# Final RMSNorm tail: how squares, gain multiplies, row scaling and output stores are split over ScalarE, VectorE and the DMA queues

A Trainium2 kernel in raw Bass, reviewed for correctness before it was run.

## The reference

~~~python
import jax, jax.numpy as jnp
from jax import lax
import numpy as np
D_MODEL = 1024
BATCH = 1
SEQ = 256
DEPTH = 2
CHUNK = 64
Q_BLOCK = 128
CONV_WIDTH = 1024
CONV_GROUPS = 16
CONV_K = 3
MLA_HEADS = 16
QK_NOPE = 64
QK_ROPE = 32
V_DIM = 64
Q_LORA = 256
KV_LORA = 128
ROPE_THETA = 10000.0
N_BRANCH = 2
D_FF_DENSE = 2816
N_EXPERTS = 8
TOP_K = 2
D_FF_EXPERT = 1792
N_DENSE = (DEPTH + 1) // 2
N_MOE = DEPTH // 2
EPS = 1e-6
IN_SIZES = (CONV_WIDTH, CONV_WIDTH, CONV_WIDTH, Q_LORA, KV_LORA + QK_ROPE, N_BRANCH * D_MODEL)
IN_COLS = sum(IN_SIZES)
kernel_name = "hybrid_shortconv_mla_moe_trunk"
def rmsnorm(x, g):
    xf = x.astype(jnp.float32)
    inv = lax.rsqrt(jnp.mean(xf * xf, axis=-1, keepdims=True) + EPS)
    return (xf * inv).astype(x.dtype) * g
def rope_tables(positions):
    inv_freq = ROPE_THETA ** (-jnp.arange(0, QK_ROPE, 2, dtype=jnp.float32) / QK_ROPE)
    ang = positions.astype(jnp.float32)[..., None] * inv_freq
    return jnp.cos(ang), jnp.sin(ang)
def apply_rope(t, cos, sin):
    t1, t2 = jnp.split(t, 2, axis=-1)
    cos = cos.astype(t.dtype)
    sin = sin.astype(t.dtype)
    return jnp.concatenate([t1 * cos - t2 * sin, t1 * sin + t2 * cos], axis=-1)
def short_conv_mixer(gate_b, gate_c, u, conv_w, w_out):
    z = gate_c * u
    z = lax.conv_general_dilated(
        z, conv_w.astype(z.dtype), window_strides=(1,), padding=[(CONV_K - 1, 0)],
        dimension_numbers=("NWC", "WIO", "NWC"), feature_group_count=CONV_WIDTH)
    return (gate_b * z) @ w_out
def chunk_causal_attention(q_nope, q_rope, k_nope, k_rope, v):
    B, S, H, _ = q_nope.shape
    n_blk = S // Q_BLOCK
    scale = (QK_NOPE + QK_ROPE) ** -0.5
    k_chunk = jnp.arange(S) // CHUNK
    def to_blocks(t):
        return jnp.moveaxis(t.reshape((B, n_blk, Q_BLOCK) + t.shape[2:]), 1, 0)
    def one_block(args):
        blk, qn, qr = args
        s = (jnp.einsum("bqhd,bkhd->bhqk", qn, k_nope).astype(jnp.float32)
             + jnp.einsum("bqhr,bkr->bhqk", qr, k_rope).astype(jnp.float32)) * scale
        q_chunk = (blk * Q_BLOCK + jnp.arange(Q_BLOCK)) // CHUNK
        mask = k_chunk[None, :] <= q_chunk[:, None]
        s = jnp.where(mask[None, None], s, -jnp.inf)
        p = jax.nn.softmax(s, axis=-1).astype(v.dtype)
        return jnp.einsum("bhqk,bkhd->bqhd", p, v)
    o = lax.map(one_block, (jnp.arange(n_blk), to_blocks(q_nope), to_blocks(q_rope)))
    return jnp.moveaxis(o, 0, 1).reshape(B, S, H, V_DIM)
def mla_mixer(c_q, c_kv_full, cos, sin, g_q, g_kv, w_uq, w_ukv, w_o):
    B, S, _ = c_q.shape
    c_q = rmsnorm(c_q, g_q)
    q = (c_q @ w_uq).reshape(B, S, MLA_HEADS, QK_NOPE + QK_ROPE)
    q_nope = q[..., :QK_NOPE]
    q_rope = apply_rope(q[..., QK_NOPE:], cos[:, :, None, :], sin[:, :, None, :])
    c_kv = rmsnorm(c_kv_full[..., :KV_LORA], g_kv)
    k_rope = apply_rope(c_kv_full[..., KV_LORA:], cos, sin)
    kv = (c_kv @ w_ukv).reshape(B, S, MLA_HEADS, QK_NOPE + V_DIM)
    k_nope = kv[..., :QK_NOPE]
    v = kv[..., QK_NOPE:]
    o = chunk_causal_attention(q_nope, q_rope, k_nope, k_rope, v)
    return o.reshape(B, S, MLA_HEADS * V_DIM) @ w_o
def swiglu(t, w_gate, w_up, w_down):
    return (jax.nn.silu(t @ w_gate) * (t @ w_up)) @ w_down
def moe_swiglu(x, w_router, w_gate, w_up, w_down):
    B, S, D = x.shape
    t = x.reshape(B * S, D)
    logits = (t @ w_router).astype(jnp.float32)
    top_vals, top_idx = lax.top_k(logits, TOP_K)
    top_w = jax.nn.softmax(top_vals, axis=-1)
    gates = jnp.sum(jax.nn.one_hot(top_idx, N_EXPERTS, dtype=jnp.float32) * top_w[..., None], axis=1)
    out = jnp.zeros_like(t)
    for e in range(N_EXPERTS):
        out = out + gates[:, e:e + 1].astype(t.dtype) * swiglu(t, w_gate[e], w_up[e], w_down[e])
    return out.reshape(B, S, D)
def setup_inputs(seed: int = 0) -> dict:
    key = jax.random.key(seed)
    ks = jax.random.split(key, 32)
    def nrm(k, shape, fan_in):
        return jax.random.normal(k, shape, jnp.float32) * (fan_in ** -0.5)
    def gain(k, shape):
        return 1.0 + 0.05 * jax.random.normal(k, shape, jnp.float32)
    x = jax.random.normal(ks[0], (BATCH, SEQ, D_MODEL), jnp.float32)
    offset = jax.random.randint(ks[1], (BATCH,), 0, 64, dtype=jnp.int32) * CHUNK
    positions = offset[:, None] + jnp.arange(SEQ, dtype=jnp.int32)[None, :]
    H = MLA_HEADS
    return {
        "x": x,
        "positions": positions,
        "norm_mix": gain(ks[2], (DEPTH, D_MODEL)),
        "w_in": nrm(ks[3], (DEPTH, D_MODEL, IN_COLS), D_MODEL),
        "b_gate": 0.02 * jax.random.normal(ks[4], (DEPTH, N_BRANCH * D_MODEL), jnp.float32),
        "conv_w": nrm(ks[5], (DEPTH, CONV_K, 1, CONV_WIDTH), CONV_K),
        "w_conv_out": nrm(ks[6], (DEPTH, CONV_WIDTH, D_MODEL), CONV_WIDTH),
        "norm_q": gain(ks[7], (DEPTH, Q_LORA)),
        "norm_kv": gain(ks[8], (DEPTH, KV_LORA)),
        "w_uq": nrm(ks[9], (DEPTH, Q_LORA, H * (QK_NOPE + QK_ROPE)), Q_LORA),
        "w_ukv": nrm(ks[10], (DEPTH, KV_LORA, H * (QK_NOPE + V_DIM)), KV_LORA),
        "w_attn_out": nrm(ks[11], (DEPTH, H * V_DIM, D_MODEL), H * V_DIM),
        "w_mix_out": nrm(ks[12], (DEPTH, D_MODEL, D_MODEL), D_MODEL),
        "norm_ffn": gain(ks[13], (DEPTH, D_MODEL)),
        "dense_w_gate": nrm(ks[14], (N_DENSE, D_MODEL, D_FF_DENSE), D_MODEL),
        "dense_w_up": nrm(ks[15], (N_DENSE, D_MODEL, D_FF_DENSE), D_MODEL),
        "dense_w_down": nrm(ks[16], (N_DENSE, D_FF_DENSE, D_MODEL), D_FF_DENSE),
        "router_w": nrm(ks[17], (N_MOE, D_MODEL, N_EXPERTS), D_MODEL),
        "moe_w_gate": nrm(ks[18], (N_MOE, N_EXPERTS, D_MODEL, D_FF_EXPERT), D_MODEL),
        "moe_w_up": nrm(ks[19], (N_MOE, N_EXPERTS, D_MODEL, D_FF_EXPERT), D_MODEL),
        "moe_w_down": nrm(ks[20], (N_MOE, N_EXPERTS, D_FF_EXPERT, D_MODEL), D_FF_EXPERT),
        "norm_final": gain(ks[21], (D_MODEL,)),
    }
def reference(x, positions, norm_mix, w_in, b_gate, conv_w, w_conv_out, norm_q, norm_kv,
              w_uq, w_ukv, w_attn_out, w_mix_out, norm_ffn, dense_w_gate, dense_w_up,
              dense_w_down, router_w, moe_w_gate, moe_w_up, moe_w_down, norm_final):
    cos, sin = rope_tables(positions)
    split_at = [int(v) for v in np.cumsum(IN_SIZES)[:-1]]
    h = x
    for layer in range(DEPTH):
        xn = rmsnorm(h, norm_mix[layer])
        proj = xn @ w_in[layer]
        gate_b, gate_c, u, c_q, c_kv_full, gate_logits = jnp.split(proj, split_at, axis=-1)
        y_a = short_conv_mixer(gate_b, gate_c, u, conv_w[layer], w_conv_out[layer])
        y_b = mla_mixer(c_q, c_kv_full, cos, sin, norm_q[layer], norm_kv[layer],
                        w_uq[layer], w_ukv[layer], w_attn_out[layer])
        g_a, g_b = jnp.split(jax.nn.sigmoid(gate_logits + b_gate[layer]), N_BRANCH, axis=-1)
        h = h + (g_a * y_a + g_b * y_b) @ w_mix_out[layer]
        xn = rmsnorm(h, norm_ffn[layer])
        i = layer // 2
        if layer % 2 == 0:
            f = swiglu(xn, dense_w_gate[i], dense_w_up[i], dense_w_down[i])
        else:
            f = moe_swiglu(xn, router_w[i], moe_w_gate[i], moe_w_up[i], moe_w_down[i])
        h = h + f
    return rmsnorm(h, norm_final)
_drawn_inputs = setup_inputs
def setup_inputs(seed=0):
    import zlib
    import numpy as np
    out = dict(_drawn_inputs(seed))
    spreads = {}
    factors = {'norm_q': 2.828, 'norm_kv': 3.466}
    for name, (base, spread) in spreads.items():
        noise = np.random.default_rng([zlib.crc32(name.encode()), seed]).standard_normal(out[name].shape)
        drawn = base * np.exp(spread * noise) if base else spread * noise
        out[name] = __import__('jax').numpy.asarray(drawn.astype(out[name].dtype))
    for name, factor in factors.items():
        out[name] = (out[name] * factor).astype(out[name].dtype)
    return out
~~~

## The kernel before

This version passed the check below.

Parts that the change does not touch are left out, as marked.

~~~python
from contextlib import ExitStack
import concourse.bass as bass
import numpy as np
from concourse import mybir
F32 = mybir.dt.float32
F32R = mybir.dt.float32r
I32 = mybir.dt.int32
U32 = mybir.dt.uint32
ACT = mybir.ActivationFunctionType
ALU = mybir.AluOpType
AX = mybir.AxisListType.X
ds = bass.ds
P = 128
D = 1024
KC = D // P
S = 256
NT = S // P
DEPTH = 2
CHUNK = 64
CONV_K = 3
HEADS, NOPE, ROPE, VD = 16, 64, 32, 64
QK = NOPE + ROPE
RH = ROPE // 2
Q_LORA, KV_LORA = 256, 128
LAT = Q_LORA + KV_LORA + ROPE
LC = (Q_LORA + KV_LORA) // P
F_DENSE, F_EXPERT, EXPERTS = 2816, 1792, 8
EPS = 1e-6
THETA = 10000.0
SCALE = float(QK) ** -0.5
MASKED = -1e30
NB = 512
HB = 256
HC = HB // P
SLOT = 2048
G_CHUNKS = ((0, 3), (3, 3), (6, 2))
COL_B, COL_C, COL_U, COL_LAT, COL_G = 0, D, 2 * D, 3 * D, 3 * D + LAT
BLK_LAT, BLK_CU, BLK_B, BLK_GATE0, BLK_UQ, BLK_UKV, BLK_CONV, BLK_GATE, BLK_CONV1, BLK_ATT, BLK_MIX, MIXER = (
    0, 1, 5, 7, 8, 9, 10, 11, 14, 15, 17, 19)
DENSE = F_DENSE // HB
MIX = (0, MIXER + DENSE)
FFN = (MIXER, 2 * MIXER + DENSE)
SLAB_SIZES = tuple(n * NB for _, n in G_CHUNKS)
LAT_SIZES = tuple(n * LAT for _, n in G_CHUNKS)
UQ_SIZES = (2 * NB,) * 3
UKV_SIZES = (2 * NB, NB, NB)
FFN_SIZES = (SLOT,) * 3
# ... lines 48 to 60 left out
GRANULE_AHEAD = {6 * g + s: (BLK_GATE + g + 1, j) for g in range(2) for s, j in ((2, 0), (4, 1), (6, 2))}
# ... lines 62 to 64 left out
GATE_BLK = (BLK_GATE0, BLK_GATE, BLK_GATE + 1, BLK_GATE + 2)
GATE_PAIR = (PAIR_GATE0, PAIR_GATE, PAIR_GATE + 1, PAIR_GATE + 2)
GATE_SLOTS = 6
HALF = F_EXPERT // 2
HN, HK = HALF // 2, HALF // P
FIRST_KEY = 4096.0
GU_N = 2 * KC
STEPS = 2 * EXPERTS
ROUNDS = 3
RAW_SLOTS, W_SLOTS, SLOT_W = 12, 8, 1024
GRANULES = [(r, k, n) for r in range(ROUNDS) for k in range(STEPS + 1) for n in range(GU_N + HK)
            if (k < STEPS if n < GU_N else k > 0)]
SEQ = {g: i for i, g in enumerate(GRANULES)}
PER_ROUND = len(GRANULES) // ROUNDS
def granule_width(n):
    return HALF if n < GU_N else D
PAIRS_E = EXPERTS // 2
SMALL = P // 2
LARGE_AT = ((0, 0), (1, 1), (3, 0))
SMALL_AT = ((0, 1), (1, 0), (2, 0), (2, 1), (3, 1))
LARGE = len(LARGE_AT)
RANKED_AT = LARGE_AT + SMALL_AT
# ... lines 87 to 90 left out
SMALL_STEPS = [k for k in range(STEPS) if is_small(k)]
def small_steps(r, k):
    return len(SMALL_STEPS) * r + SMALL_STEPS.index(k)
SPLITS = []
for i in range(0, len(GRANULES), 2):
    SPLITS += [(i, 2)] if granule_width(GRANULES[i][2]) == granule_width(GRANULES[i + 1][2]) else [(i, 1), (i + 1, 1)]
SPLIT_OF = {i + x: m for m, (i, n) in enumerate(SPLITS) for x in range(n)}
def slot_history(slots):
    return [i - slots if i >= slots else None for i in range(len(GRANULES))]
H_SLOTS = (2, 3, 4, 5)
def h_slots_read(r, slots):
    return SPLIT_OF[max(i for i in range(PER_ROUND * r, PER_ROUND * (r + 1)) if (i + RAW_SLOTS // 2) % RAW_SLOTS in slots)] + 1
RAW_BEFORE, W_BEFORE = slot_history(RAW_SLOTS), slot_history(W_SLOTS)
BETWEEN = {(STEPS - 1, 20): ("hidden", STEPS - 1, 0)}
# ... lines 105 to 120 left out
BETWEEN_ORDER = [BETWEEN[at] for at in sorted(BETWEEN)]
TURN = {what: i for i, what in enumerate(BETWEEN_ORDER)}
def build_trunk(nc, x, positions, norm_mix, w_in, b_gate, conv_w, w_conv_out, norm_q, norm_kv, w_uq, w_ukv,
# ... lines 124 to 126 left out
    with ctx:
# ... lines 128 to 141 left out
        def sem(name):
            return ctx.enter_context(nc.semaphore(name))
# ... lines 144 to 158 left out
        COL_LAT_GAIN, COL_NORM = DEPTH * CONV_K * KC, DEPTH * (CONV_K * KC + LC)
        NCOL = COL_NORM + 2 * DEPTH * KC
# ... lines 161 to 222 left out
        bank = [ctx.enter_context(nc.psum_tensor(f"bank{i}", [P, NB], F32)) for i in range(8)]
        B_QK, B_S, B_PT, B_O = 4, 5, 6, 7
        B_T = 4
        T_FIRST, T_MIXER1 = (0, 1, 2, 3, 6, 7, 0, 1), (6, 7, 6, 7)
        B_LAT, B_LT = 4, 6
# ... lines 228 to 265 left out
        B_GU, B_HT = 4, 6
        B_X, B_Y, B_GATE, B_UP = (2, 3), (0, 1), (4, 5), (6, 7)
        B_XHI, B_XLO = (4, 5, 6, 7), (2, 3, 0, 1)
        B_BACK = (4, 5, 6, 7)
        OUTS = 1 + PAIRS - 2
# ... lines 271 to 275 left out
        def wait_residual(eng, N):
# ... lines 277 to 282 left out
            else:
                eng.wait_ge(h_new, (4, 4 + 4 * PAIRS_E)[N // 2 - 1])
        def tap_col(L, n, c):
            at_col = (L * CONV_K + n) * KC + c
# ... lines 287 to 290 left out
        FIRST = [(c, j, c - c0) for j, (c0, n) in enumerate(G_CHUNKS) for c in range(c0, c0 + n)]
        LAST_OF = {c0 + n - 1: j for j, (c0, n) in enumerate(G_CHUNKS)}
# ... lines 293 to 337 left out
        def wait_x_read(eng, r, what):
# ... lines 339 to 347 left out
            elif kind == "gate":
                eng.wait_ge(gate_in, PAIRS_E * r + n + 1)
            else:
                eng.wait_ge(h_new, 4 + 4 * (PAIRS_E * r + n) + q + 1)
        def overflow(eng):
            eng.wait_ge(flag_made, 1)
            return eng.value_load(flag[0:1, 0:1], min_val=0, max_val=1)
        def more_rounds(eng, round_of):
            with eng.If(overflow(eng) > 0):
                for r in range(1, ROUNDS):
                    round_of(r)
        def end_or_more_rounds(eng, over, round_of, end):
            with eng.If(over < 1):
                end(0)
# ... lines 362 to 367 left out
        def _(sp):
            loaded_reg = sp.alloc_register("loaded")
            def load(b, j, first, parts, settled=False):
# ... lines 371 to 376 left out
                if settled or b >= 2:
                    sp.wait_ge(lo_made[j], b - 1)
                if settled or b >= 1:
                    sp.wait_ge(raw_in[j], loaded)
                for dst, src in parts:
                    sp.dma_start(dst, src).then_inc(raw_in[j], 16)
            def slot(b, j, n, width):
                return raw[:, b % 2, j, 0:n * width].rearrange("p (c n) -> p c n", n=width)
# ... lines 385 to 402 left out
            def input_half(u):
                part = slice(u * NB, (u + 1) * NB)
                sp.dma_start(h[:, :, part], x[0].rearrange("(t p) d -> p t d", p=P)[:, :, part]).then_inc(h_in[u], 16)
            input_half(0)
            for L in range(DEPTH):
                B = MIX[L]
                w_in_c = chunks(w_in[L])
                if L == 0:
                    for c, j, at_c in FIRST[2:]:
                        if c == 4:
                            input_half(1)
                        sp.dma_start(raw[:, 0, j, at_c * LAT:(at_c + 1) * LAT], w_in_c[:, c, COL_LAT:COL_LAT + LAT]).then_inc(
                            raw_in[LAST_OF[c]] if c in LAST_OF else first_in[c], 16)
                else:
# ... lines 417 to 429 left out
                slab(B + BLK_CONV1, B, chunks(w_conv_out[L]), NB)
                for u in range(2):
                    slab(B + BLK_ATT + u, B, chunks(w_attn_out[L]), u * NB)
                for u in range(2):
                    slab(B + BLK_MIX + u, B, chunks(w_mix_out[L]), u * NB)
                if L == 0:
                    ffn(FFN[0], FFN[0], DENSE, chunks(dense_w_gate[0]), chunks(dense_w_up[0]), chunks(dense_w_down[0]))
                else:
                    def expert_loads(r):
                        experts_at = {}
                        if r:
                            sp.wait_ge(back_made, 4 * PAIRS_E * r)
                        for i in range(PER_ROUND * r, PER_ROUND * (r + 1)):
                            _, k, n = GRANULES[i]
                            if n == 0 and k % 2 == 0:
                                if k == 0:
                                    experts_at[0] = 0
                                else:
                                    if k == 2:
                                        sp.wait_ge(order_made, 1)
                                    at_rank = sorted_at(k // 4, k // 2 % 2)
                                    experts_at[k // 2] = sp.value_load(order[0:1, at_rank:at_rank + 1], min_val=0, max_val=EXPERTS - 1)
                            if RAW_BEFORE[i] is None:
                                s = (i + RAW_SLOTS // 2) % RAW_SLOTS
                                sp.wait_ge(lo_made[s % 6 // 2], MIX[1] + (BLK_MIX, BLK_MIX + 1)[s < RAW_SLOTS // 2] + 1)
                            else:
                                sp.wait_ge(e_lo_made, SPLIT_OF[RAW_BEFORE[i]] + 1)
                            if n < GU_N:
                                w, c, col = (moe_w_gate, moe_w_up)[n // KC][0], n % KC, k % 2 * HALF
                                src = w[ds(experts_at[k // 2], 1), c * P:(c + 1) * P, col:col + HALF]
                            else:
                                row = ((k - 1) % 2 * HK + n - GU_N) * P
                                src = moe_w_down[0][ds(experts_at[(k - 1) // 2], 1), row:row + P, :]
                            sp.dma_start(raw_of(i)[:, 0, :], src.rearrange("o p n -> (o p) n")).then_inc(e_raw_in[i % RAW_SLOTS], 16)
                    expert_loads(0)
                    more_rounds(sp, expert_loads)
            for t, scaled in enumerate((scaled_act, scaled_dve)):
                for u in range(2):
                    part = slice(u * NB, (u + 1) * NB)
                    sp.wait_ge(scaled, u + 1)
                    sp.dma_start(out[0, t * P:(t + 1) * P, part], weighted_sum[:, t, part]).then_inc(stored, 16)
            sp.wait_ge(stored, 16 * 4)
        @block.gpsimd
        def _(pool):
            links = [0]
            def link(ins):
                links[0] += 1
                ins.then_inc(pool_link, 1)
                pool.wait_ge(pool_link, links[0])
            link(pool.memset(ident[:, :], 0.0))
            pool.affine_select(out=ident[:, :], in_=ident[:, :], compare_op=ALU.not_equal, fill=1.0, base=0,
                               pattern=[[-1, P]], channel_multiplier=1).then_inc(ident_made, 1)
            for t in range(NT):
                pool.dma_start(pos_i[:, t:t + 1], positions[0, t * P:(t + 1) * P].rearrange("(p o) -> p o", o=1)).then_inc(pos_in, 16)
            pool.memset(minus_half, -0.5)
            link(pool.memset(mask[:, :], 0.0))
            pool.memset(mask[0:CHUNK, CHUNK:P], MASKED)
            pool.memset(mask[0:CHUNK, 2 * P + CHUNK:3 * P], MASKED)
            pool.memset(lat_scale[:, 0:2], 1.0 / Q_LORA)
            pool.memset(lat_scale[:, 2:4], 1.0 / KV_LORA)
            inv_freq = np.float32(THETA) ** (-np.arange(0, ROPE, 2, dtype=np.float32) / np.float32(ROPE))
            for n in range(RH):
                last = pool.memset(freq[:, n:n + 1], float(inv_freq[n]))
            last.then_inc(consts_made, 1)
            def norm_root(N):
                pool.wait_ge(sq_act, N + 1)
                pool.wait_ge(sq_dve, N + 1)
                link(pool.tensor_scalar(var, sq_sum, 1.0 / D, EPS, ALU.mult, ALU.add))
                pool.tensor_tensor(rstd[N], var, minus_half[:, 0:2], ALU.pow).then_inc(rstd_made, 1)
            norm_root(0)
            pool.dma_start(rwt[:, :].rearrange("p (c e) -> p c e", e=EXPERTS),
                           router_w[0].rearrange("(c p) e -> p c e", p=P)).then_inc(router_in, 16)
            for L in range(DEPTH):
                if L:
                    norm_root(2 * L)
                pool.wait_ge(lat_squared, 4 * (L + 1))
                link(pool.tensor_tensor(lat_var, lat_sq, lat_scale, ALU.mult))
                link(pool.tensor_scalar(lat_var, lat_var, EPS, None, ALU.add))
                link(pool.tensor_tensor(lat_rstd, lat_var, minus_half, ALU.pow))
                pool.wait_ge(rstd_made, 2 * L + 1)
                for n in range(2):
                    pool.tensor_tensor(lat_rstd[:, 2 * n:2 * n + 2], lat_rstd[:, 2 * n:2 * n + 2], rstd[2 * L],
# ... lines 512 to 522 left out
                if L == 1:
                    pool.dma_start(gain[:, :], norm_ffn[1].partition_broadcast(P)).then_inc(gain_in, 16)
                    pool.iota(iota_i[:, :], pattern=[[1, ROUNDS * P]], base=1, channel_multiplier=0).then_inc(iota_made, 1)
                    link(pool.memset(ones[:, :], 1.0))
# ... lines 527 to 534 left out
            pool.wait_ge(gain_in, 16)
            pool.dma_start(gain[:, :], norm_final.partition_broadcast(P)).then_inc(gain_in, 16)
            for t in range(NT):
                pool.wait_ge(var_made, t + 1)
                pool.tensor_tensor(rstd[4][:, t:t + 1], var[:, t:t + 1], minus_half[:, 0:1], ALU.pow).then_inc(rstd_made, 1)
        @block.scalar
        def _(act):
            def hi(b, j, n, first, settled=False, by_kind=False):
# ... lines 543 to 547 left out
                if by_kind:
                    dst, src = kinds_first(dst), kinds_apart(src)
                act.activation(dst, src, ACT.Copy).then_inc(hi_made[j], 1)
            def his(L, b):
                first = MIX[L] if b < MIXER else FFN[L]
# ... lines 553 to 557 left out
            def transposed_hi(use, dst, banks=range(4)):
                for n in banks:
                    act.wait_ge(tr_made, 4 * use + n + 1)
                    act.activation(dst[:, 2 * n:2 * n + 2, :], bank[B_T + n][:, :].rearrange("p (c s) -> p c s", s=S),
                                   ACT.Copy).then_inc(tr_hi, 1)
            def residual_hi(N, use, halves, at_bank=(4, 5, 6, 7)):
                for n in (n for u in halves for n in (2 * u, 2 * u + 1)):
# ... lines 565 to 569 left out
            def first_hi_of(b, first, part):
# ... lines 571 to 573 left out
                act.wait_ge(used[reader], value)
                act.activation(w_hi[:, weight_slot(b, 0), cols_of], raw[:, b % 2, 0, cols_of], ACT.Copy).then_inc((chunk_hi, hi_made[0])[part], 1)
            def values_in(L, c):
                act.wait_ge(used[2 * c], MIX[L] + BLK_UKV + 1)
                for t in range(NT):
                    act.activation(values_of(t, c), bank[2 * ((PAIR_UKV + c) % 2) + t][:, :], ACT.Copy).then_inc(act_out[t], 1)
            def even_keys_in(L, n):
                act.wait_ge(keys_moved, 4 * L + n + 1)
                act.activation(keys_of(n)[0:NOPE, 0:4:2, :], keys_bank(n)[0:NOPE, :].rearrange("p (h s) -> p h s", s=S),
                               ACT.Copy).then_inc(keys_in, 1)
            def out_copy(L, pair, dst):
                for t in range(NT):
                    wait_out(act, L, pair, t)
                    act.activation(dst(t), bank[2 * (pair % 2) + t][:, :], ACT.Copy,
                                   scale=rstd[2 * L][:, t:t + 1] if pair < PAIR_UQ else 1.0).then_inc(act_out[t], 1)
            def mixer(L):
                B = MIX[L]
                if L == 0:
                    def tokens_hi(c):
                        act.wait_ge(tr_made if c % 2 else first_tr, c // 2 + 1)
                        act.activation(aT_hi[:, c, :], bank[T_FIRST[c]][:, 0:S], ACT.Copy,
                                       scale=norm_gain_col(0, c)).then_inc(tr_hi if c % 2 else first_aT_hi, 1)
                    def weights_hi(c, j, at_c):
                        part = slice(at_c * LAT, (at_c + 1) * LAT)
                        act.wait_ge(raw_in[LAST_OF[c]] if c in LAST_OF else first_in[c], 16)
                        act.activation(w_hi[:, j, part], raw[:, 0, j, part], ACT.Copy).then_inc(hi_made[LAST_OF[c]] if c in LAST_OF else first_hi, 1)
                    weights_hi(*FIRST[0])
                    act.wait_ge(gain0_made, 1)
# ... lines 602 to 610 left out
                else:
# ... lines 612 to 615 left out
                    his(L, BLK_CU)
                act.wait_ge(rstd_made, 2 * L + 1)
                for t in range(NT):
                    act.wait_ge((out_made, used[2])[t], (OUTS * L + 1, MIX[L] + BLK_LAT + 1)[t])
# ... lines 620 to 622 left out
                for t in range(NT):
                    act.activation(mixed[:, t, LAT - ROPE:LAT], bank[B_LAT + t][:, LAT - ROPE:LAT], ACT.Copy,
                                   scale=rstd[2 * L][:, t:t + 1]).then_inc(lat_scaled, 1)
                if L == 0:
                    hi(B + BLK_CU + 1, 0, SLAB_SIZES[0], B)
                act.wait_ge(lat_rstd_made, 2 * (L + 1))
                for t in range(NT):
                    for n, (a, b) in enumerate(((0, Q_LORA), (Q_LORA, Q_LORA + KV_LORA))):
                        act.activation(mixed[:, t, a:b], bank[B_LAT + t][:, a:b], ACT.Copy,
                                       scale=lat_rstd[:, 2 * n + t:2 * n + t + 1]).then_inc(lat_scaled, 1)
                if L == 0:
                    act.wait_ge(angle_made, 1)
                    act.activation(ang[:, 2:4, :, :], ang[:, 0:2, :, :], ACT.Sin).then_inc(sines_made, 1)
                for p in range(6):
# ... lines 637 to 645 left out
                    if p == 1:
                        for c in range(LC):
                            act.wait_ge(lat_tr, 2 * L + (1 if c < 2 else 2))
                            act.activation(lT_hi[:, c, :], bank[B_LT + c // 2][:, c % 2 * S:(c % 2 + 1) * S], ACT.Copy,
                                           scale=latent_gain_col(L, c)).then_inc(lat_hi, 1)
                    if p == 4:
                        for n in range(4):
                            act.wait_ge(z_tr, 4 * L + n + 1)
                            act.activation(zT[:, 2 * n:2 * n + 2, :], bank[B_T + n][:, :].rearrange("p (c s) -> p c s", s=S),
                                           ACT.Copy).then_inc(z_in, 1)
                hi(B + BLK_GATE0, 2, SLAB_SIZES[2], B)
                hi(B + BLK_UQ, 0, UQ_SIZES[0], B)
                for n in range(4):
                    act.wait_ge(prod_made, 4 * L + n + 1)
                    act.activation(bT_hi[:, 2 * n:2 * n + 2, :], acc[:, 2 * n:2 * n + 2, :], ACT.Copy).then_inc(prod_hi, 1)
                for j in (1, 2):
                    hi(B + BLK_UQ, j, UQ_SIZES[j], B)
# ... lines 663 to 678 left out
                def transposed_p_in(n):
                    act.wait_ge(p_tr, HEADS * L + n - 1)
                    if n >= 3:
                        act.wait_ge(o_made, HEADS * L + n - 2)
                    act.activation(pT[:, :], bank[B_PT][:, 0:3 * P], ACT.Copy).then_inc(p_in, 1)
                for n in range(HEADS + 3):
                    if n < HEADS:
# ... lines 686 to 733 left out
            def residual_copies(banks):
                for n in banks:
                    act.wait_ge(tr_made, 28 + n + 1)
                    act.activation(hT[:, 2 * n:2 * n + 2, :], bank[B_T + n][:, :].rearrange("p (c s) -> p c s", s=S),
                                   ACT.Copy).then_inc(hT_act, 1)
            def expert_hi(first):
                for m in sorted({SPLIT_OF[first], SPLIT_OF[first + 1]}):
# ... lines 741 to 745 left out
                    else:
                        act.wait_ge(e_used, W_BEFORE[i + n - 1] + 1)
                    act.activation(split_of(hi_slot, m), raw_of(i, n), ACT.Copy).then_inc(e_hi_made, 1)
            def silu(F, fb):
                for t in range(NT):
                    act.wait_ge((gu_made, used[1])[t], (fb + 1, F + 1)[t])
                    act.activation(sg[:, t, :], bank[B_GU + t][:, 0:HB], ACT.Silu,
                                   scale=rstd[1][:, t:t + 1]).then_inc(silu_made, 1)
            def hidden_hi(fb, dst=hT_hi):
                act.wait_ge(hid_tr, fb + 1)
                act.activation(dst[:, :, :], bank[B_HT][:, :].rearrange("p (c s) -> p c s", s=S), ACT.Copy).then_inc(hT_hi_made, 1)
            def ffn_step(F, fb, first, ahead):
                hi(F - 1, 2, SLOT, first, True)
# ... lines 759 to 776 left out
            F = FFN[0]
            hi(F + 1, 0, SLOT, F, True)
            act.wait_ge(rstd_made, 2)
            silu(F, 0)
            hi(F + 1, 1, SLOT, F, True)
# ... lines 782 to 789 left out
            mixer(1)
            act.wait_ge(rstd_made, 4)
            for t in range(NT):
                act.wait_ge(weighed, 2 + t + 1)
                act.activation(xn_hi[:, t, :], hg[:, t, :], ACT.Copy, scale=rstd[3][:, t:t + 1]).then_inc(xn_hi_made, 1)
            act.wait_ge(lmax_made, 1)
            for t in range(NT):
                act.activation(rt[:, t, 5, 0:1], rt[:, t, 4, 0:1], ACT.Exp, scale=rstd[3][:, t:t + 1]).then_inc(lexp_made, 1)
            expert_hi(6)
            def tokens_of(p, x, b):
# ... lines 800 to 803 left out
            def pair_hi(r, p, q, b):
                act.wait_ge(x_hi_tr, 4 * (PAIRS_E * r + p) + q + 1)
                dst = xT[:, 2 * q:2 * q + 2, :]
                for x in (1, 0):
                    last = act.activation(dst[:, :, small_hi(p, x) if is_small_expert(p, x) else slice(0, P)], tokens_of(p, x, b), ACT.Copy)
                last.then_inc(x_hi_in, 1)
            def pair_lo(r, p, q, b):
                act.wait_ge(x_lo_tr, 4 * (PAIRS_E * r + p) + q + 1)
                dst = xT[:, 2 * q:2 * q + 2, :]
                for x in (1, 0):
                    last = act.activation(dst[:, :, small_lo(p, x) if is_small_expert(p, x) else slice(2 * P, 3 * P)], tokens_of(p, x, b), ACT.Copy)
                last.then_inc(x_lo_in, 1)
            def sel_transposed(r, p, b):
                act.wait_ge(selT_tr, PAIRS_E * r + p + 1)
                act.activation(selT[:, p % 2, :, :], bank[b][:, :].rearrange("p (x s) -> p x s", s=S), ACT.Copy).then_inc(selT_in, 1)
            def slot_gates(r, p, b):
                act.wait_ge(gate_tr, PAIRS_E * r + p + 1)
                act.activation(slot_gate[:, p % 2, :], bank[b][:, 0:2], ACT.Copy).then_inc(gate_in, 1)
            def fold_low(r, k, banks, part):
                s = small_steps(r, k)
# ... lines 824 to 826 left out
                for u in range(2):
                    act.activation(fold[:, u * HN:(u + 1) * HN], bank[banks[u]][:, 0:HN], ACT.Copy).then_inc(e_fold_made, 1)
            def expert_silu(r, k, rows):
                if is_small(k):
# ... lines 831 to 837 left out
            def hidden_hi_half(r, k, q, b):
                act.wait_ge(e_hid_tr, 2 * (STEPS * r + k) + q + 1)
                if is_small(k):
                    act.activation(hT_small[k % 2][:, :, 0, :], bank[b][:, 0:HK * SMALL].rearrange("p (c s) -> p c s", s=SMALL),
                                   ACT.Copy).then_inc(e_hT_hi_made, 2)
                else:
                    c0, c1 = ((0, 4), (4, HK))[q]
                    act.activation(hT_hi_buf[:, c0 * P:c1 * P], bank[b][:, 0:(c1 - c0) * P], ACT.Copy).then_inc(e_hT_hi_made, 1)
            def output_hi(r, e):
                act.wait_ge(gate_in, PAIRS_E * r + e // 2 + 1)
                for u in range(2):
                    if e == EXPERTS - 1 and u == 0:
# ... lines 850 to 852 left out
                    act.activation(y_of[e % 2][0][:, u * NB:(u + 1) * NB], bank[B_Y[u]][:, :], ACT.Copy,
                                   scale=slot_gate[:, e // 2 % 2, e % 2:e % 2 + 1]).then_inc(y_hi_made, 1)
            def residual_high(r):
                act.wait_ge(h_new, 4 + 4 * (PAIRS_E * r + PAIRS_E - 1))
                act.wait_ge(e_lo_made, h_slots_read(r, H_SLOTS[0:2]))
                for t in range(NT):
                    act.activation(h_hi[:, t, :], h[:, t, :], ACT.Copy).then_inc(h_hi_made, 1)
            def experts(r):
                for q, b in enumerate(B_XHI):
# ... lines 862 to 879 left out
                            slot_gates(r, m, b)
                    if (k, n) == (STEPS - 1, GU_N + 3):
                        hidden_hi_half(r, STEPS - 1, 0, B_X[TURN["hidden", STEPS - 1, 0] % 2])
                    if (k, n) == (STEPS, GU_N + 3):
                        residual_high(r)
                        if r == 0:
                            over.append(overflow(act))
                def from_banks(k, n):
                    if k < STEPS and is_small(k):
                        if n == KC:
                            fold_low(r, k, B_GATE, 0)
                        elif n == KC + 3:
                            expert_silu(r, k, SMALL)
                        elif n == GU_N:
                            fold_low(r, k, B_UP, 1)
                    elif n == KC:
                        expert_silu(r, k, P)
                for i in range(PER_ROUND * r, PER_ROUND * (r + 1), 2):
                    for x in (i, i + 1):
                        if x == i + 1:
                            from_banks(*GRANULES[x][1:])
                            if x + 1 < PER_ROUND * (r + 1):
                                from_banks(*GRANULES[x + 1][1:])
                        elif x == PER_ROUND * r:
                            from_banks(*GRANULES[x][1:])
                        _, k, n = GRANULES[x]
                        between(k, n)
                        if n == GU_N + HK - 1 and k % 2 == 0:
                            output_hi(r, k // 2 - 1)
                    if i + W_SLOTS < PER_ROUND * (r + 1):
                        expert_hi(i + W_SLOTS)
            def end(r):
                for q in range(4):
                    act.wait_ge(back_made, 4 * (PAIRS_E * r + PAIRS_E - 1) + q + 1)
                    act.activation(hg[:, q // 2, q % 2 * NB:(q % 2 + 1) * NB], bank[B_BACK[q]][:, :], ACT.Square, scale=D ** -0.5,
                                   accum_out=part_sq[:, q // 2, q % 2:q % 2 + 1]).then_inc(squared, 1)
                act.wait_ge(rstd_made, 5)
                act.wait_ge(weighted, 2)
                for u in range(2):
                    part = weighted_sum[:, 0, u * NB:(u + 1) * NB]
                    act.activation(part, part, ACT.Copy, scale=rstd[4][:, 0:1]).then_inc(scaled_act, 1)
            over = []
            experts(0)
            end_or_more_rounds(act, over[0], experts, end)
        @block.vector
        def _(dve):
            links = [0]
            def link(*ins):
                for i in ins:
                    links[0] += 1
                    i.then_inc(dve_link, 1)
                dve.wait_ge(dve_link, links[0])
            def lo(b, j, n, by_kind=False):
                s = weight_slot(b, j)
                dve.wait_ge(hi_made[j], b + 1)
                dst, src, high = w_lo[:, s, 0:n], raw[:, b % 2, j, 0:n], w_hi[:, s, 0:n].bitcast(F32)
                if by_kind:
                    dst, src, high = kinds_first(dst), kinds_apart(src), kinds_first(high)
                dve.tensor_tensor(dst, src, high, ALU.subtract).then_inc(lo_made[j], 1)
            def first_lo_of(b, turn, part):
                cols_of = (slice(0, NB), slice(NB, SLAB_SIZES[0]))[part]
                dve.wait_ge((chunk_hi, hi_made[0])[part], (turn, b + 1)[part])
                s = weight_slot(b, 0)
                dve.tensor_tensor(w_lo[:, s, cols_of], raw[:, b % 2, 0, cols_of], w_hi[:, s, cols_of].bitcast(F32),
                                  ALU.subtract).then_inc((chunk_lo, lo_made[0])[part], 1)
            def move_keys(L, n):
                dve.wait_ge(keys_made, 4 * L + n + 1)
                dve.tensor_copy(keys_of(n)[0:NOPE, 1:4:2, :],
                                keys_bank(n)[NOPE:2 * NOPE, :].rearrange("p (h s) -> p h s", s=S)).then_inc(keys_moved, 1)
            def los(L, b):
                for j in range(3 if b < MIXER else 2):
                    lo(MIX[L] + b, j, mixer_sizes(b)[j])
            def square_tile(N):
                wait_residual(dve, N)
                dve.tensor_tensor_reduce(out=xs[:, 1, :], in0=h[:, 1, :], in1=h[:, 1, :], scale=1.0, scalar=0.0,
                                         op0=ALU.mult, op1=ALU.add, accum_out=sq_sum[:, 1:2]).then_inc(sq_dve, 1)
            def end(_):
                dve.wait_ge(gain_in, 32)
                for t in range(NT):
                    for u in range(2):
                        if u:
                            dve.wait_ge(squared, 2 * t + 2)
                            dve.tensor_scalar(var[:, t:t + 1], part_sq[:, t, 0:1], part_sq[:, t, 1:2], EPS, ALU.add, ALU.add).then_inc(var_made, 1)
                        part = slice(u * NB, (u + 1) * NB)
                        dve.wait_ge(squared, 2 * t + u + 1)
                        dve.tensor_tensor(weighted_sum[:, t, part], bank[B_BACK[2 * t + u]][:, :], gain[:, part], ALU.mult).then_inc(weighted, 1)
                dve.wait_ge(rstd_made, 6)
                dve.wait_ge(weighted, 4)
                for u in range(2):
                    part = weighted_sum[:, 1, u * NB:(u + 1) * NB]
                    dve.tensor_scalar(part, part, rstd[4][:, 1:2], None, ALU.mult).then_inc(scaled_dve, 1)
            def transposed_lo(use, dst, dst_hi, banks=range(4)):
                for n in banks:
                    dve.wait_ge(tr_hi, 4 * use + n + 1)
                    dve.tensor_tensor(dst[:, 2 * n:2 * n + 2, :], bank[B_T + n][:, :].rearrange("p (c s) -> p c s", s=S),
                                      dst_hi[:, 2 * n:2 * n + 2, :].bitcast(F32), ALU.subtract).then_inc(tr_lo, 1)
            def residual_lo(N, use, halves, at_bank=(4, 5, 6, 7)):
                for n in (n for u in halves for n in (2 * u, 2 * u + 1)):
                    dve.wait_ge(tr_hi, 4 * use + n + 1)
                    for x in range(2):
                        last = dve.scalar_tensor_tensor(out=aT_lo[:, 2 * n + x, :], in0=bank[at_bank[n]][:, x * S:(x + 1) * S],
                                                        scalar=norm_gain_col(N, 2 * n + x),
                                                        in1=aT_hi[:, 2 * n + x, :].bitcast(F32), op0=ALU.mult, op1=ALU.subtract)
                    last.then_inc(tr_lo, 1)
            def heads_of(t, d):
                return t.rearrange("p (h d) -> p h d", d=d)
            def rotary_table():
                dve.wait_ge(pos_in, 16 * NT)
                dve.wait_ge(consts_made, 1)
                link(dve.tensor_copy(posf[:, :], pos_i[:, :]))
                link(*[dve.tensor_scalar(turns[:, 0, t, :], freq[:, :], posf[:, t:t + 1], None, ALU.mult) for t in range(NT)])
                magic = 1.5 * 2.0 ** 23
                two_pi = 2.0 * np.pi
                part1 = float(np.float32(6.28125))
                part2 = float(np.floor((two_pi - part1) * 2.0 ** 20) / 2.0 ** 20)
                part3 = float(np.float32(two_pi - part1 - part2))
                link(dve.tensor_scalar(turns[:, 1], turns[:, 0], 1.0 / two_pi, magic, ALU.mult, ALU.add))
                link(dve.tensor_scalar(turns[:, 2], turns[:, 1], magic, None, ALU.subtract))
                for part in (part1, part2, part3):
                    link(dve.scalar_tensor_tensor(out=turns[:, 0], in0=turns[:, 2], scalar=-part, in1=turns[:, 0],
                                                  op0=ALU.mult, op1=ALU.add))
                link(dve.tensor_scalar(ang[:, 0], turns[:, 0], 3.1415925, -3.1415925, ALU.min, ALU.max))
                dve.tensor_scalar(ang[:, 1], ang[:, 0], 0.5, None, ALU.mult).then_inc(angle_made, 1)
            def rotary_sines():
                dve.wait_ge(sines_made, 1)
                dve.tensor_copy(sin[:, :, :], ang[:, 2])
                link(dve.tensor_tensor(turns[:, 3], ang[:, 3], ang[:, 3], ALU.mult))
# ... lines 1007 to 1010 left out
            def add_down(t, u):
                dve.wait_ge((down_made, used[2])[u], (1, FFN[0] + DENSE)[u])
                part = h[:, t, u * NB:(u + 1) * NB]
                dve.tensor_tensor(part, part, bank[2 * t + u][:, :], ALU.add).then_inc(h_new, 1)
            def mixer(L):
                B = MIX[L]
                def add_bias(g):
                    for t in range(NT):
                        wait_out(dve, L, GATE_PAIR[g], t)
                        part = gates[:, t, g * NB:(g + 1) * NB]
                        dve.scalar_tensor_tensor(out=part, in0=bank[2 * (GATE_PAIR[g] % 2) + t][:, :], scalar=rstd[2 * L][:, t:t + 1],
                                                 in1=part, op0=ALU.mult, op1=ALU.add).then_inc(dve_out[t], 1)
                if L == 0:
                    dve.wait_ge(gain0_tr, 1)
# ... lines 1025 to 1066 left out
                dve.tensor_tensor(k_rope[:, :, 0:RH], kt[0], kt[1], ALU.subtract).then_inc(k_rope_made, 1)
                dve.tensor_tensor(k_rope[:, :, RH:], kt[2], kt[3], ALU.add).then_inc(k_rope_made, 1)
                for p in range(6):
                    if L == 0 and p == 0:
# ... lines 1071 to 1122 left out
                for t in range(NT):
# ... lines 1124 to 1131 left out
                    dve.tensor_tensor(q1, r[0], r[1], ALU.subtract).then_inc(heads_ready, 1)
                    dve.tensor_tensor(q2, r[2], r[3], ALU.add).then_inc(heads_ready, 1)
                los(L, BLK_GATE)
                for n in range(HEADS + 3):
# ... lines 1136 to 1179 left out
                for u in range(2):
                    for t in range(NT):
# ... lines 1182 to 1184 left out
                        wait_read(dve, L, PAIR_ATT + u, t)
                        dve.tensor_tensor(m, m, g_b, ALU.add).then_inc(m_made, 1)
                    if u == 0:
                        lo(B + BLK_ATT + 1, 2, SLAB_SIZES[2])
# ... lines 1189 to 1263 left out
            F = FFN[0]
# ... lines 1265 to 1429 left out
        def _(pe):
# ... lines 1431 to 1707 left out
            F = FFN[0]
# ... lines 1709 to 1910 left out
_INS = ["x", "positions", "norm_mix", "w_in", "b_gate", "conv_w", "w_conv_out", "norm_q", "norm_kv", "w_uq", "w_ukv",
        "w_attn_out", "w_mix_out", "norm_ffn", "dense_w_gate", "dense_w_up", "dense_w_down", "router_w",
        "moe_w_gate", "moe_w_up", "moe_w_down", "norm_final"]
def kernel(**inputs):
# ... lines 1915 to 1920 left out
    for name in _INS:
        a = _np.ascontiguousarray(inputs[name])
        arrays[f"in_{name}"] = a
        args.append(nc.dram_tensor(f"in_{name}", a.shape, _mybir.dt.from_np(a.dtype), kind="ExternalInput").ap())
    args.append(nc.dram_tensor("out_0", (1, S, D), F32, kind="ExternalOutput").ap())
# ... lines 1926 to 1929 left out
~~~

## The change

The change shortens the kernel's tail after the last expert pair has put the new residual in the four `B_BACK` banks. VectorE now waits before each gain multiply for `back_made` to announce its bank, and the first three can run while ScalarE forms the squares of the same data. The final per-row scaling is shared: each of the two engines scales one half of token tile 0 and one half of tile 1, so the first stores can leave earlier. ScalarE issues one of the four output stores itself and SP issues the other three.

~~~diff
--- before.py
+++ after.py
@@ -462,13 +462,12 @@
                                 src = moe_w_down[0][ds(experts_at[(k - 1) // 2], 1), row:row + P, :]
                             sp.dma_start(raw_of(i)[:, 0, :], src.rearrange("o p n -> (o p) n")).then_inc(e_raw_in[i % RAW_SLOTS], 16)
                     expert_loads(0)
                     more_rounds(sp, expert_loads)
-            for t, scaled in enumerate((scaled_act, scaled_dve)):
-                for u in range(2):
-                    part = slice(u * NB, (u + 1) * NB)
-                    sp.wait_ge(scaled, u + 1)
-                    sp.dma_start(out[0, t * P:(t + 1) * P, part], weighted_sum[:, t, part]).then_inc(stored, 16)
+            for t, u, scaled, n in ((0, 0, scaled_dve, 1), (0, 1, scaled_act, 1), (1, 1, scaled_dve, 2)):
+                part = slice(u * NB, (u + 1) * NB)
+                sp.wait_ge(scaled, n)
+                sp.dma_start(out[0, t * P:(t + 1) * P, part], weighted_sum[:, t, part]).then_inc(stored, 16)
             sp.wait_ge(stored, 16 * 4)
         @block.gpsimd
         def _(pool):
             links = [0]
@@ -912,13 +911,15 @@
                 for q in range(4):
                     act.wait_ge(back_made, 4 * (PAIRS_E * r + PAIRS_E - 1) + q + 1)
                     act.activation(hg[:, q // 2, q % 2 * NB:(q % 2 + 1) * NB], bank[B_BACK[q]][:, :], ACT.Square, scale=D ** -0.5,
                                    accum_out=part_sq[:, q // 2, q % 2:q % 2 + 1]).then_inc(squared, 1)
-                act.wait_ge(rstd_made, 5)
-                act.wait_ge(weighted, 2)
-                for u in range(2):
-                    part = weighted_sum[:, 0, u * NB:(u + 1) * NB]
-                    act.activation(part, part, ACT.Copy, scale=rstd[4][:, 0:1]).then_inc(scaled_act, 1)
+                for t, u in ((0, 1), (1, 0)):
+                    part = weighted_sum[:, t, u * NB:(u + 1) * NB]
+                    act.wait_ge(rstd_made, 5 + t)
+                    act.wait_ge(weighted, 2 * t + u + 1)
+                    act.activation(part, part, ACT.Copy, scale=rstd[4][:, t:t + 1]).then_inc(scaled_act, 1)
+                act.wait_ge(scaled_act, 2)
+                act.dma_start(out[0, P:2 * P, 0:NB], weighted_sum[:, 1, 0:NB]).then_inc(stored, 16)
             over = []
             experts(0)
             end_or_more_rounds(act, over[0], experts, end)
         @block.vector
@@ -952,23 +953,30 @@
             def square_tile(N):
                 wait_residual(dve, N)
                 dve.tensor_tensor_reduce(out=xs[:, 1, :], in0=h[:, 1, :], in1=h[:, 1, :], scale=1.0, scalar=0.0,
                                          op0=ALU.mult, op1=ALU.add, accum_out=sq_sum[:, 1:2]).then_inc(sq_dve, 1)
-            def end(_):
+            def end(r):
+                def weigh_back(q):
+                    part = slice(q % 2 * NB, (q % 2 + 1) * NB)
+                    dve.wait_ge(back_made, 4 * (PAIRS_E * r + PAIRS_E - 1) + q + 1)
+                    dve.tensor_tensor(weighted_sum[:, q // 2, part], bank[B_BACK[q]][:, :], gain[:, part], ALU.mult).then_inc(weighted, 1)
+                def variance(t):
+                    dve.wait_ge(squared, 2 * t + 2)
+                    dve.tensor_scalar(var[:, t:t + 1], part_sq[:, t, 0:1], part_sq[:, t, 1:2], EPS, ALU.add, ALU.add).then_inc(var_made, 1)
+                def scale_back(t, u):
+                    part = weighted_sum[:, t, u * NB:(u + 1) * NB]
+                    dve.wait_ge(rstd_made, 5 + t)
+                    dve.wait_ge(weighted, 2 * t + u + 1)
+                    dve.tensor_scalar(part, part, rstd[4][:, t:t + 1], None, ALU.mult).then_inc(scaled_dve, 1)
                 dve.wait_ge(gain_in, 32)
-                for t in range(NT):
-                    for u in range(2):
-                        if u:
-                            dve.wait_ge(squared, 2 * t + 2)
-                            dve.tensor_scalar(var[:, t:t + 1], part_sq[:, t, 0:1], part_sq[:, t, 1:2], EPS, ALU.add, ALU.add).then_inc(var_made, 1)
-                        part = slice(u * NB, (u + 1) * NB)
-                        dve.wait_ge(squared, 2 * t + u + 1)
-                        dve.tensor_tensor(weighted_sum[:, t, part], bank[B_BACK[2 * t + u]][:, :], gain[:, part], ALU.mult).then_inc(weighted, 1)
-                dve.wait_ge(rstd_made, 6)
-                dve.wait_ge(weighted, 4)
-                for u in range(2):
-                    part = weighted_sum[:, 1, u * NB:(u + 1) * NB]
-                    dve.tensor_scalar(part, part, rstd[4][:, 1:2], None, ALU.mult).then_inc(scaled_dve, 1)
+                weigh_back(0)
+                weigh_back(1)
+                variance(0)
+                weigh_back(2)
+                scale_back(0, 0)
+                variance(1)
+                weigh_back(3)
+                scale_back(1, 1)
             def transposed_lo(use, dst, dst_hi, banks=range(4)):
                 for n in banks:
                     dve.wait_ge(tr_hi, 4 * use + n + 1)
                     dve.tensor_tensor(dst[:, 2 * n:2 * n + 2, :], bank[B_T + n][:, :].rearrange("p (c s) -> p c s", s=S),
~~~

## The check

The check is the build for the chip, then a run in the instruction-level simulator with its race detector on. The run must end, and the outputs must be finite and agree with the reference within bounds. The ways it can end:

A. it passes
B. a data race: two accesses to the same memory (SBUF, PSUM or DRAM) that nothing orders, a PSUM bank conflict among them
C. a semaphore race: a wait that different increments can meet, or an increment or clear that is not ordered with a wait and can change what the wait sees
D. deadlock or hang: instructions wait on each other for ever, whether the build finds the cycle, the simulator stops, or the run times out
E. NaN or inf turns up in an output or on the way
F. wrong values: finite, but they differ from the reference by more than the check allows
G. a read of memory that was never written or still holds another tile's data, or an access out of bounds
H. the build refuses the kernel: no space, an operand or instruction that the hardware rules do not allow, or a check of the builder such as low-precision accumulation
I. the chip stops the program with an error

## The review, before the run

**PSUM banks 4 to 7 (`B_BACK`).** PE writes them and signals `back_made`. There are two readers. ScalarE runs `act.activation(hg[...], bank[B_BACK[q]][:, :], ACT.Square, ...)` after `back_made >= 4 * (PAIRS_E * r + PAIRS_E - 1) + q + 1`. VectorE's new `weigh_back(q)` runs `dve.tensor_tensor(weighted_sum[...], bank[B_BACK[q]][:, :], gain[:, part], ALU.mult)` after the same wait.

With r = 0 and q = 0, both engines wait for `back_made >= 13`. Both then read all 128 partitions and all 512 columns of bank 4. Nothing orders the two reads.

The old loop had `dve.wait_ge(squared, 2 * t + u + 1)` before each multiply, so the square of bank q finished first. The new code waits on `squared` only in `variance(t)`. `variance(0)` needs `squared >= 2` and comes after `weigh_back(0)` and `weigh_back(1)`, too late for banks 4 and 5. It says nothing about bank 6 before `weigh_back(2)`. `variance(1)` needs `squared >= 4` and does order `weigh_back(3)`. So three of the four banks have unordered ScalarE and VectorE accesses.

Neither instruction writes PSUM, so by value there is no hazard. The Trainium skill's "PSUM — Partial Sum Buffer" page nevertheless counts a ScalarE read and a VectorE read of one bank and quadrant as a collision that raises an error and corrupts the reads. The removed wait had no other evident purpose for u = 0, since `back_made` would have sufficed for the data. The older `even_keys_in` likewise waits for `keys_moved` before ScalarE reads a bank that VectorE reads. A detector that covers bank conflicts should report this pair.

**`weighted_sum`.** VectorE writes quarters 0 to 3 in order, so `weighted` counts 1 to 4. ScalarE scales (0,1) at `weighted >= 2` and (1,0) at `>= 3`. VectorE scales (0,0) at 1 and (1,1) at 4. Each `2 * t + u + 1` names the right quarter, and each quarter is scaled once. Safe, unless the hidden allocation aliases it with `hg`, whose square is no longer ordered before the multiply.

**`rstd[4]` and `var`.** Pool raises `rstd_made` to 5 and then 6 after `var_made` 1 and 2. Both scalers wait for `5 + t`. Safe.

**`part_sq`.** `variance(t)` waits for `squared >= 2 * t + 2`, and ScalarE increments in q order. Safe.

**`gain`.** `dve.wait_ge(gain_in, 32)` still precedes every multiply. Safe.

**Stores.** SP takes (0,0) at `scaled_dve` 1, (0,1) at `scaled_act` 1 and (1,1) at `scaled_dve` 2. ScalarE stores (1,0) after its own `scaled_act >= 2`, so the scale has completed. The four destinations are disjoint and cover the output.

**`stored`.** Three SP stores and one ScalarE store add 64. The only wait is `16 * 4`, which needs all four, so two queues sharing the semaphore creates no ambiguous wait. `end` runs in one branch only, so there is one ScalarE store.

**Deadlock.** All four squares need only `back_made`. `variance(0)` then unlocks Pool, which unlocks `scale_back(0, 0)`, and VectorE goes on to `variance(1)`. No cycle.

**Rounds.** The new VectorE wait uses r as ScalarE's does. For r = 0 the targets are 13 to 16.

**Numerics and rules.** The operations and order per element are unchanged: gain first, then rstd. Each VectorE multiply has one PSUM and one SBUF input. A ScalarE DMA is allowed.

The least trusted place is `weigh_back`: its `back_made` wait replaces the order after the square on the same bank. The doubt left is whether the detector counts two reads as a bank conflict.

A 27%, B 63%, C 3%, D 2%, E 0.5%, F 1%, G 1%, H 2%, I 0.5%

Forecast: B

## The result

The version failed with a data race.

~~~text
PsumBankConflict: PSUM bank conflict (core 0): Activation READ(bank4) and the earlier DVE READ(bank4) both use PSUM bank 4, partitions 0-31, and nothing orders them: the earlier instruction is DVE instruction #973 and engine Activation is only synchronized with DVE instructions through #971. Two engines may not access one 2048-byte PSUM bank within the same 32-partition quadrant at the same time, reads included and whether or not their bytes overlap (here partitions 0-127 on DVE and 0-127 on Activation): the bank is one single-ported RAM per partition and the hardware does not arbitrate. On trn2 the NEFF runs to completion and NRT reports TRAINIUM_NC_ERROR_TYPE_PSUM_COLLISION (NRT_EXEC_COMPLETED_WITH_ERR, code 1004), a colliding read can return corrupted data and a colliding Activation or DVE write is mostly dropped; measured for every pairing of a PE write, an Activation read or write and a DVE read or write in one block, clean across quadrants and across banks. Order the two with a semaphore wait, or put them on different banks. (neuron-cc's scheduler fences such pairs, in a pass concourse does not run; Tile serializes the accesses to each PSUM bank.)
Prior Instruction I-11742 : DVE TensorTensor wait:S[back_made]>=13 out=[dt.float32@weighted_sum_78_set:[[2048, 128], [1, 512]]] in=[dt.float32@bank4_set:[[512, 128], [1, 512]], dt.float32@gain_63_set:[[1024, 128], [1, 512]]] op=AluOpType.mult  update:S[weighted]++1
Current Instruction I-7658 : ACT Activation wait:S[back_made]>=13 out=[dt.float32@hg_79_set:[[2048, 128], [1, 512]], dt.float32@small_71_set+36:[[64, 128], [1, 1]]] in=[dt.float32@bank4_set:[[512, 128], [1, 512]], 0, 0.03125, 0] func=ActivationFunctionType.Square  update:S[squared]++1
~~~

## The repair

A later version passed the same check. Against the failing version:

~~~diff
--- before.py
+++ after.py
@@ -948,40 +948,38 @@
                 dve.tensor_copy(keys_of(n)[0:NOPE, 1:4:2, :],
                                 keys_bank(n)[NOPE:2 * NOPE, :].rearrange("p (h s) -> p h s", s=S)).then_inc(keys_moved, 1)
             def los(L, b):
                 for j in range(3 if b < MIXER else 2):
                     lo(MIX[L] + b, j, mixer_sizes(b)[j])
             def square_tile(N):
                 wait_residual(dve, N)
                 dve.tensor_tensor_reduce(out=xs[:, 1, :], in0=h[:, 1, :], in1=h[:, 1, :], scale=1.0, scalar=0.0,
                                          op0=ALU.mult, op1=ALU.add, accum_out=sq_sum[:, 1:2]).then_inc(sq_dve, 1)
-            def end(r):
+            def end(_):
                 def weigh_back(q):
                     part = slice(q % 2 * NB, (q % 2 + 1) * NB)
-                    dve.wait_ge(back_made, 4 * (PAIRS_E * r + PAIRS_E - 1) + q + 1)
+                    dve.wait_ge(squared, q + 1)
                     dve.tensor_tensor(weighted_sum[:, q // 2, part], bank[B_BACK[q]][:, :], gain[:, part], ALU.mult).then_inc(weighted, 1)
                 def variance(t):
                     dve.wait_ge(squared, 2 * t + 2)
                     dve.tensor_scalar(var[:, t:t + 1], part_sq[:, t, 0:1], part_sq[:, t, 1:2], EPS, ALU.add, ALU.add).then_inc(var_made, 1)
-                def scale_back(t, u):
-                    part = weighted_sum[:, t, u * NB:(u + 1) * NB]
-                    dve.wait_ge(rstd_made, 5 + t)
-                    dve.wait_ge(weighted, 2 * t + u + 1)
-                    dve.tensor_scalar(part, part, rstd[4][:, t:t + 1], None, ALU.mult).then_inc(scaled_dve, 1)
                 dve.wait_ge(gain_in, 32)
                 weigh_back(0)
+                variance(0)
                 weigh_back(1)
-                variance(0)
+                dve.wait_ge(rstd_made, 5)
+                dve.wait_ge(weighted, 1)
+                dve.tensor_scalar(weighted_sum[:, 0, 0:NB], weighted_sum[:, 0, 0:NB], rstd[4][:, 0:1], None, ALU.mult).then_inc(scaled_dve, 1)
+                variance(1)
                 weigh_back(2)
-                scale_back(0, 0)
-                variance(1)
-                weigh_back(3)
-                scale_back(1, 1)
+                dve.wait_ge(rstd_made, 6)
+                dve.scalar_tensor_tensor(out=weighted_sum[:, 1, NB:], in0=bank[B_BACK[3]][:, :], scalar=rstd[4][:, 1:2],
+                                         in1=gain[:, NB:], op0=ALU.mult, op1=ALU.mult).then_inc(scaled_dve, 1)
             def transposed_lo(use, dst, dst_hi, banks=range(4)):
                 for n in banks:
                     dve.wait_ge(tr_hi, 4 * use + n + 1)
                     dve.tensor_tensor(dst[:, 2 * n:2 * n + 2, :], bank[B_T + n][:, :].rearrange("p (c s) -> p c s", s=S),
                                       dst_hi[:, 2 * n:2 * n + 2, :].bitcast(F32), ALU.subtract).then_inc(tr_lo, 1)
             def residual_lo(N, use, halves, at_bank=(4, 5, 6, 7)):
                 for n in (n for u in halves for n in (2 * u, 2 * u + 1)):
                     dve.wait_ge(tr_hi, 4 * use + n + 1)
                     for x in range(2):
~~~

## Which parts matter

Each of these was run through the same check:

- only the part of the repair at lines 957 to 960 (from `def end(r):`) of the failing version: passed the check
- only the part of the repair at lines 965 to 978 (from `def scale_back(t, u):`) of the failing version: failed with a data race, as before

## Why

The fault is the wait inside the new `weigh_back`:

`dve.wait_ge(back_made, 4 * (PAIRS_E * r + PAIRS_E - 1) + q + 1)`

ScalarE's square loop waits on the same value before it reads the same bank. With `PAIRS_E` = 4, r = 0 and q = 0, the target is 4 * 3 + 0 + 1 = 13. Both instructions in the message carry `S[back_made]>=13`, and both read `bank4_set` over 128 partitions and 512 columns.

`B_BACK` is (4, 5, 6, 7), so q = 0 is bank 4. Once `back_made` reaches 13, ScalarE may issue its `Square` and VectorE its `tensor_tensor`. No wait lies between them in either direction.

ScalarE does not wait on `weighted` until all four squares are issued. VectorE does not wait on `squared` before `weigh_back(0)`. The detector met the VectorE read first and found ScalarE synchronised only with an earlier VectorE instruction. It therefore reported the pair as unordered.

Both accesses are reads, so no value is overwritten. The rule broken concerns the bank: two engines may not use one PSUM bank within the same 32-partition quadrant at the same time, reads included. The message reports partitions 0-31.

The version before had this order. Its loop held `dve.wait_ge(squared, 2 * t + u + 1)` before each multiply, so the square of a bank completed before VectorE read it. Replacing that wait with `back_made` kept the data dependency on PE but dropped the order between the two readers.

By the code, banks 5 and 6 had the same gap. `variance(0)` needs `squared >= 2` but comes after `weigh_back(1)`, and it says nothing about the third square before `weigh_back(2)`. Bank 7 was ordered, because `variance(1)` needs `squared >= 4` and precedes `weigh_back(3)`. The message names only bank 4.

The repair's effective line is

`dve.wait_ge(squared, q + 1)`

in `weigh_back`. ScalarE's squares raise `squared` in q order, so a value of q + 1 means the square of bank q has completed. That orders each `weigh_back` read behind the square of its bank. The part at lines 957 to 960, which holds this line, passed alone. This is a cure: the semaphore forces the order the bank needs, and it also implies that `back_made` was reached. The change of `end(r)` to `end(_)` in the same part only renames a parameter that is no longer used.

The part at lines 965 to 978 failed alone, as before. It moves `variance(0)` ahead of `weigh_back(1)` and `variance(1)` ahead of `weigh_back(2)`. It also replaces the last multiply and scale with one `scalar_tensor_tensor` after `rstd_made` 6. By the code these moves order banks 5, 6 and 7 behind their squares. `weigh_back(0)` still comes first with its `back_made` wait, so bank 4 stays unordered. These lines reorganise the tail and are not needed for the cure.

The evidence does not show whether the detector would have reported banks 5 and 6 had bank 4 alone been ordered (not run). It also does not show how much time the restored order costs.

## On a chip

Yes, if the two reads overlap in time, which the code allows because both may start on the same `back_made` value. The Trainium skill's PSUM page says the hardware does not arbitrate: a ScalarE read against a VectorE read of one bank and quadrant raised the collision error (status 1004) on 20 of 20 executes of its overlap test, and colliding readers mostly got wrong data. That rests on the page and the tool message; this kernel was not run on a chip.

## The review in hindsight

The review found the fault and chose the right letter. The deciding step was to list the readers of each `B_BACK` bank, compute that both engines wait for `back_made >= 13`, and then ask what orders the reads. It traced the removed `squared` wait and found that `variance(t)` replaces it only for bank 7. It then applied the bank rule to two reads instead of stopping at "neither instruction writes PSUM".

One supporting argument is weak. The review says `even_keys_in` "likewise waits for `keys_moved` before ScalarE reads a bank that VectorE reads". In the printed lines VectorE reads `keys_bank(n)[NOPE:2 * NOPE, :]` and ScalarE reads `keys_bank(n)[0:NOPE, :]`. With `NOPE` = 64 those are partitions 64-127 and 0-63. They share no quadrant, so that wait does not show that the kernel orders two reads of one bank and quadrant. The slices in `move_keys` and `even_keys_in` would have shown this. The forecast did not depend on it, since the skill page and the removed wait were enough.

## What to carry to other kernels

When a wait is replaced by an earlier one so that two engines can start together, check what else the old wait ordered, not only whether the data is ready. For PSUM, list every engine that touches each bank and 32-partition quadrant, and count two reads by different engines as a conflict: a common wait on the producer does not order the consumers against each other. Check each bank separately, because a later wait in program order may cover some banks and leave others open.
